# A change to a kernel

A Trainium2 kernel in Tile for eight cores. Each change is traced through the code before it is run; then its result is given, and at the end why.

## The inputs

From the reference program:

~~~python
D_MODEL = 2048
BATCH = 1
SEQ = 512
DEPTH = 1
D_MIX = D_MODEL
D_ATTN = D_MIX // 2
D_CONV = D_MIX - D_ATTN
ATTN_HEAD_DIM = 64
ATTN_VALUE_DIM = 2 * ATTN_HEAD_DIM
N_ATTN_HEADS = D_ATTN // ATTN_VALUE_DIM
QK_COLS = N_ATTN_HEADS * 2 * ATTN_HEAD_DIM
V_COLS = N_ATTN_HEADS * ATTN_VALUE_DIM
GLU_COLS = 2 * D_CONV
D_IN_PROJ = 2 * QK_COLS + V_COLS + GLU_COLS
CONV_WIDTH = 31
QUERY_BLOCK = 128
REL_BUCKETS = 32
REL_MAX_EXACT = REL_BUCKETS // 2
REL_MAX_DISTANCE = 128
PEER_HEADS = 8
PEER_N_KEYS = 128
PEER_N_EXPERTS = PEER_N_KEYS * PEER_N_KEYS
PEER_KEY_DIM = 256
PEER_HALF_DIM = PEER_KEY_DIM // 2
PEER_TOPK = 16
PEER_TOKEN_BLOCK = 128
LN_EPS = 1e-5
DEEPNORM_ALPHA = (2.0 * DEPTH) ** 0.25
DEEPNORM_BETA = (8.0 * DEPTH) ** -0.25
kernel_name = "hybrid_diffattn_conformer_peer_deepnorm"
_drawn_inputs = setup_float32
def setup_float32(seed: int = 0) -> dict:
    key = jax.random.key(0)
    ks = jax.random.split(key, 24)
    f32 = jnp.float32
    nrm = lambda k, shape: jax.random.normal(k, shape, f32)
    L = DEPTH
    return {
        "x": nrm(ks[0], (BATCH, SEQ, D_MODEL)),
        "w_in": nrm(ks[1], (L, D_MODEL, D_IN_PROJ)) * D_MODEL ** -0.5,
        "b_glu": 0.02 * nrm(ks[2], (L, GLU_COLS)),
        "conv_w": nrm(ks[3], (L, CONV_WIDTH, D_CONV)) * CONV_WIDTH ** -0.5,
        "conv_b": 0.02 * nrm(ks[4], (L, D_CONV)),
        "conv_ln_g": 1.0 + 0.02 * nrm(ks[5], (L, D_CONV)),
        "conv_ln_b": 0.02 * nrm(ks[6], (L, D_CONV)),
        "lambda_q1": 0.1 * nrm(ks[7], (L, ATTN_HEAD_DIM)),
        "lambda_k1": 0.1 * nrm(ks[8], (L, ATTN_HEAD_DIM)),
        "lambda_q2": 0.1 * nrm(ks[9], (L, ATTN_HEAD_DIM)),
        "lambda_k2": 0.1 * nrm(ks[10], (L, ATTN_HEAD_DIM)),
        "subln_g": 1.0 + 0.02 * nrm(ks[11], (L, ATTN_VALUE_DIM)),
        "rel_bias": 0.1 * nrm(ks[12], (REL_BUCKETS, N_ATTN_HEADS)),
        "w_out": nrm(ks[13], (L, D_MIX, D_MODEL)) * (D_MIX ** -0.5) * DEEPNORM_BETA,
        "ln1_g": 1.0 + 0.02 * nrm(ks[14], (L, D_MODEL)),
        "ln1_b": 0.02 * nrm(ks[15], (L, D_MODEL)),
        "peer_wq": nrm(ks[16], (L, D_MODEL, PEER_HEADS * PEER_KEY_DIM)) * D_MODEL ** -0.5,
        "peer_keys": nrm(ks[17], (L, PEER_HEADS, 2, PEER_N_KEYS, PEER_HALF_DIM)) * PEER_HALF_DIM ** -0.5,
        "peer_u": nrm(ks[18], (L, PEER_N_EXPERTS, D_MODEL)) * D_MODEL ** -0.5,
        "peer_v": nrm(ks[19], (L, PEER_N_EXPERTS, D_MODEL)) * DEEPNORM_BETA,
        "ln2_g": 1.0 + 0.02 * nrm(ks[20], (L, D_MODEL)),
        "ln2_b": 0.02 * nrm(ks[21], (L, D_MODEL)),
    }
def setup_float32(seed=0):
    import zlib
    import numpy as np
    out = dict(_drawn_inputs(seed))
    spreads = {}
    factors = {'b_glu': 2.91,
     'conv_ln_g': 2.832,
     'conv_ln_b': 3.117,
     'lambda_q2': 3.453,
     'lambda_k2': 5.172,
     'ln2_g': 8.247,
     'ln2_b': 7.945,
     'lambda_q1': 3.561,
     'lambda_k1': 4.627,
     'subln_g': 2.932}
    for name, (base, spread) in spreads.items():
        noise = np.random.default_rng([zlib.crc32(name.encode()), seed]).standard_normal(out[name].shape)
        drawn = base * np.exp(spread * noise) if base else spread * noise
        out[name] = __import__('jax').numpy.asarray(drawn.astype(out[name].dtype))
    for name, factor in factors.items():
        out[name] = (out[name] * factor).astype(out[name].dtype)
    return out
def setup_inputs():
    return {k: jnp.asarray(v).astype(jnp.bfloat16) for k, v in setup_float32(0).items()}
~~~

## The kernel

This version passes the check below. Parts that the changes do not touch are left out, as marked.

~~~python
import math
import numpy as np
from concourse import mybir
import concourse.bass as bass
from concourse.kernels.custom_comms.mesh import tile_mesh_allgather_device, tile_mesh_alltoall_device
C8 = ("core_a", "core_b", "hbm")
BF = mybir.dt.bfloat16
HF = mybir.dt.float16
F32 = mybir.dt.float32
U32 = mybir.dt.uint32
ALU = mybir.AluOpType
ACT = mybir.ActivationFunctionType
AX = mybir.AxisListType
ALPHA = 2.0 ** 0.25
EPS = 1e-5
NEG = -1e30
G8 = [list(range(8))]
N_PE_T = 2
MB = mybir.EngineType
def input_shard_spec():
    return {
        "conv_w": (None, None, C8),
# ... lines 23 to 32 left out
def _bucket_onehot():
    j = np.arange(640)
    dist = 511 - j
    n = np.maximum(dist, 1).astype(np.float32)
    large = 16 + (np.log(n / 16) / math.log(8.0) * 16 + 1e-4).astype(np.int32)
    large = np.minimum(large, 31)
    b = np.where(dist < 16, np.maximum(dist, 0), large)
    oh = np.zeros((33, 640), np.float32)
    oh[b, j] = 1.0
    oh[:32, dist < 0] = 0.0
    oh[32, dist < 0] = 1.0
    return oh
def kernel(tc, ins, outs):
    nc = tc.nc
    out = outs[0]
    f16 = np.float16
    c_ident = nc.inline_tensor(np.eye(128).astype(f16), name="c_ident")
    c_blk = nc.inline_tensor((np.kron(np.eye(16), np.ones((8, 8))) / 2048.0).astype(np.float32), name="c_blk")
    c_iota = nc.inline_tensor(np.tile(np.arange(128).astype(f16), (128, 1)), name="c_iota")
    c_iota16 = nc.inline_tensor(np.tile(np.tile(np.repeat(np.arange(16), 16), 2).astype(f16), (128, 1)), name="c_iotas")
    c_oh = nc.inline_tensor(_bucket_onehot().astype(f16), name="c_oh")
    sel = np.zeros((128, 136), f16)
    sel[np.arange(128), 7 + 8 * (np.arange(128) % 16)] = 1.0
    c_sel = nc.inline_tensor(sel, name="c_sel")
    pid = nc.sync.partition_id()
    pida = nc.scalar.partition_id()
    V, S, PE, PL = nc.vector, nc.scalar, nc.tensor, nc.gpsimd
    with (
        tc.sbuf_pool(name="persist", bufs=1) as pp,
        tc.psum_pool(name="psum", bufs=1) as psp,
        tc.tile_pool(name="dram", bufs=1, space=bass.MemoryType.DRAM) as dp,
        tc.manual_schedule(engines={MB.PE, MB.DVE, MB.Activation, MB.Pool, MB.SP}),
    ):
        NB = {"mm": 3, "tp": 2, "sm": 2, "g": 1}
        def bank(tag, shape=(128, 512), dt=F32):
            return psp.tile(list(shape), dt, name="b_" + tag, tag=tag, bufs=NB[tag])
        ut = [pp.tile([128, 16, 128], BF, name=f"ut{i}", tag=f"u{i}") for i in range(12)]
        he = pp.tile([128, 4, 16, 128], HF, name="he")
        q2 = pp.tile([128, 2, 512], HF, name="q2")
        x1T = pp.tile([128, 8, 2, 512], HF, name="x1T")
        wqs = pp.tile([128, 16, 256], BF, name="wqs")
        identb = pp.tile([128, 128], BF, name="identb")
        identh = pp.tile([128, 128], HF, name="identh")
        blk = pp.tile([128, 128], F32, name="blk")
        sel = pp.tile([128, 136], HF, name="sel")
        iota = pp.tile([128, 128], HF, name="iota")
        iota16 = pp.tile([128, 2, 16, 16], HF, name="iota16")
        gb = pp.tile([128, 4, 256], BF, name="gb")
        cst = pp.tile([128, 8], F32, name="cst")
        keysT = pp.tile([128, 2, 128], BF, name="keysT")
        yn = pp.tile([128, 4, 256], HF, name="yn")
        V.memset(cst[:, 0:8], -0.5)
        x1 = x1T[:].rearrange("p r b f -> p (r b) f")
        sps = {}
        wqp = {}
        def wq(h, b):
            for c in range(2):
                if b == 0:
                    wqp[h, c] = bank("mm")
                for r in range(8):
                    k = 2 * r + b
                    PE.matmul(wqp[h, c][:, 0:256], wqs[:, k, c * 128:(c + 1) * 128], x1[:, k, h * 256:(h + 1) * 256], start=(k == 0), stop=(k == 15))
                if b == 1:
                    S.activation(q2[:, c, h * 256:(h + 1) * 256], wqp[h, c][:, 0:256], ACT.Copy)
        def sub_scores(t):
            sps[t] = ps = bank("sm")
            for c in range(2):
                PE.matmul(ps[:, c * 128:(c + 1) * 128], q2[:, c, t * 128:(t + 1) * 128], keysT[:, c], start=True, stop=True)
        up = {}
        def umul(i, h=None, lo=0, hi=16):
            c = slice(0, 512) if h is None else slice(h * 256, h * 256 + 256)
            ts = slice(0, 4) if h is None else slice(2 * h, 2 * h + 2)
            n = c.stop - c.start
            if lo == 0:
                up[i, h] = bank("mm")
            ps = up[i, h]
            for k in range(lo, hi):
                PE.matmul(ps[:, 0:n], ut[i][:, k, :], x1[:, k, c], start=(k == 0), stop=(k == 15))
            if hi == 16:
                S.activation(he[:, ts, i, :], ps[:, 0:n].rearrange("p (t f) -> p t f", f=128), ACT.Gelu)
        with tc.sbuf_pool(name="ph1", bufs=1) as p1:
            xT = p1.tile([128, 16, 512], BF, name="xT")
            wsrc = ins["w_in"][0].rearrange("(k p) c -> p k c", p=128)
            offs = [4096, 3072, 0, 1024, 2048]
            w = [p1.tile([128, 16, 128], BF, name=f"w{i}", tag=f"w{i}") for i in range(5)]
            for t0, t1, lo, hi in ((0, 512, 0, 8), (0, 256, 8, 16), (256, 512, 8, 16)):
                nc.sync.dma_start_transpose(out=xT[:, lo:hi, t0:t1], in_=ins["x"][0, t0:t1, lo * 128:hi * 128])
            S.dma_start(out=identh[:], in_=c_ident[:, :])
            cwb = p1.tile([31, 128], BF, name="cwb")
            S.dma_start(out=cwb[:], in_=ins["conv_w"][0])
            vecs = p1.tile([128, 12], BF, name="vecs")
            vecf = p1.tile([128, 12], F32, name="vecf")
            def load_w(i, q, p):
                q.dma_start(out=w[i][:], in_=wsrc[:, :, bass.ds(p * 128 + offs[i], 128)])
# ... lines 127 to 130 left out
            for i in range(2, 5):
                load_w(i, nc.sync, pid)
            cbz = p1.tile([128, 128], BF, name="cbz")
            PL.memset(cbz[:], 0.0)
            PL.dma_start(out=cbz[0:1, :], in_=ins["conv_b"][:, :])
            rbr = p1.tile([32, 1], BF, name="rbr")
            PL.dma_start(out=rbr[:], in_=ins["rel_bias"][:, :])
            oh = p1.tile([33, 640], HF, name="oh")
            PL.dma_start(out=oh[:], in_=c_oh[:, :])
            lamv = p1.tile([64, 4], BF, name="lamv")
            for i, nm in enumerate(("lambda_q1", "lambda_k1", "lambda_q2", "lambda_k2")):
                PL.dma_start(out=lamv[:, i:i + 1], in_=ins[nm][0].unsqueeze(1))
            for i, nm in enumerate(("conv_ln_g", "conv_ln_b", "subln_g")):
                PL.dma_start(out=vecs[:, 3 + i:4 + i], in_=ins[nm][0, 0:128].unsqueeze(1))
            onerow = p1.tile([128, 128], BF, name="onerow")
            ones = p1.tile([128, 128], F32, name="ones")
            hp = p1.tile([128, 544], HF, name="hp")
            q0 = p1.tile([128, 512], HF, name="q0")
            q1 = p1.tile([128, 512], HF, name="q1")
            wo = p1.tile([128, 16, 256], BF, name="wo")
            xo = p1.tile([128, 4, 256], BF, name="xo")
            kraw = p1.tile([128, 2, 128], BF, name="kraw")
            kT = p1.tile([128, 512], HF, name="kT")
            rbx = p1.tile([33, 128], BF, name="rbx")
            cb = p1.tile([128, 640], BF, name="cb")
            cbd = dp.tile([128 * 640], BF, name="cbd")
            TB = p1.tile([128, 512], BF, name="TB")
            diag = p1.tile([128, 31, 64], BF, name="diag", tag="diag")
            dup = p1.tile([128, 64], HF, name="dup")
            convp = [p1.tile([128, 2, 256], HF, name=f"convp{h}") for h in range(2)]
            un = [p1.tile([128, 2048], BF, name=f"un{i}", tag=f"w{i + 2}") for i in range(N_PE_T)]
            def load_un(i, q=PL):
                q.dma_start(out=un[i][:], in_=ins["peer_u"][0, i * 128:(i + 1) * 128, :])
            uts = {}
            def u_transpose(i, tag):
                uts[i] = []
                for hh in range(2):
                    ptu = bank(tag, (128, 8, 128), BF)
                    uts[i].append(ptu)
                    for k in range(8):
                        kk = hh * 8 + k
                        PE.transpose(ptu[:, k], un[i][:, kk * 128:(kk + 1) * 128], identb[:])
            def u_evac(i):
                S.activation(ut[i][:, 0:8], uts[i][0][:], ACT.Copy)
                V.tensor_copy(out=ut[i][:, 8:16], in_=uts[i][1][:])
            def rstd(dst, var, eps):
                PL.tensor_scalar(out=dst, in0=var, scalar1=eps, scalar2=None, op0=ALU.add)
                PL.tensor_tensor(out=dst, in0=dst, in1=cst[:, 0:dst.shape[1]], op=ALU.pow)
            if True:
                V.memset(onerow[:], 0.0)
# ... lines 181 to 183 left out
                V.memset(rbx[32:33, :], NEG)
                PL.memset(q0[64:128, :], 0.0)
                PL.memset(q1[0:64, :], 0.0)
                V.tensor_copy(out=identb[:], in_=identh[:])
                pcw = bank("tp", (128, 32), BF)
                PE.transpose(pcw[:, 0:31], cwb[:], identb[0:31, 0:31])
                cwT = p1.tile([128, 31], F32, name="cwT")
                V.tensor_scalar(out=cwT[:], in0=pcw[:, 0:31], scalar1=0.5, scalar2=None, op0=ALU.mult)
                V.tensor_copy(out=rbx[0:32, :], in_=rbr[:].to_broadcast([32, 128]))
                for lo, n in ((0, 512), (512, 128)):
                    pb = bank("sm")
                    PE.matmul(pb[:, 0:n], rbx[:], oh[:, lo:lo + n], start=True, stop=True)
                    S.activation(cb[:, lo:lo + n], pb[:, 0:n], ACT.Copy)
                V.tensor_tensor(out=dup[:], in0=identh[:, 0:64], in1=identh[:, 64:128], op=ALU.add)
                for j in range(31):
                    V.tensor_scalar(out=diag[:, j], in0=dup[:], scalar1=cwT[:, j:j + 1], scalar2=None, op0=ALU.mult)
# ... lines 200 to 204 left out
                prod = p1.tile([64, 2], F32, name="prod")
                lv = lamv[:].rearrange("p (a b) -> p a b", b=2)
                V.tensor_tensor(out=prod[:].unsqueeze(2), in0=lv[:, :, 0:1], in1=lv[:, :, 1:2], op=ALU.mult)
                nc.sync.dma_start(out=cbd[:].rearrange("(p f) -> p f", p=128), in_=cb[:])
                wov = ins["w_out"][0].rearrange("(k p) c -> p k c", p=128)
                nc.sync.dma_start(out=wo[:, 8:16], in_=wov[:, 8:16])
                nc.sync.dma_start(out=TB[:], in_=cbd[127:127 + 639 * 128].rearrange("(p f) -> p f", f=639)[:, 0:512])
                nc.sync.dma_start(out=wo[:, 0:8], in_=wov[:, 0:8])
                nc.sync.dma_start(out=xo[:], in_=ins["x"][0].rearrange("(q p) d -> p q d", p=128)[:, :, bass.ds(pid * 256, 256)])
                for i, (nm, lo) in enumerate((("ln1_g", 0), ("ln1_g", 128), ("ln1_b", 0), ("ln1_b", 128))):
                    nc.sync.dma_start(out=vecs[:, 6 + i:7 + i], in_=ins[nm][0, bass.ds(pid * 256 + lo, 128)].unsqueeze(1))
                nc.sync.dma_start(out=kraw[:], in_=ins["peer_keys"][0, 0].rearrange("c n d -> n c d"))
                nc.sync.dma_start(out=wqs[:], in_=ins["peer_wq"][0].rearrange("(k p) c -> p k c", p=128))
                pga = [[bank("mm"), bank("mm")], [bank("mm"), bank("g")]]
                def ga(i, h, lo, hi):
                    for k in range(lo, hi):
                        PE.matmul(pga[h][i][:, 0:256], w[i][:, k, :], xT[:, k, h * 256:h * 256 + 256], start=(k == 0), stop=(k == 15))
                for i in range(2):
                    for h in range(2):
                        ga(i, h, 0, 8)
                for h in range(2):
                    for i in range(2):
                        ga(i, h, 8, 16)
                plam = bank("sm")
                PE.matmul(plam[:, 0:2], ones[0:64, :], prod[:], start=True, stop=True)
                def glu(h):
                    th = p1.tile([128, 256], F32, name="th", tag="th", bufs=2)
                    S.activation(th[:], pga[h][0][:, 0:256], ACT.Tanh, bias=vecf[:, 1:2], scale=0.5)
                    V.tensor_scalar(out=th[:], in0=th[:], scalar1=1.0, scalar2=None, op0=ALU.add)
                    V.scalar_tensor_tensor(out=hp[:, 30 + h * 256:286 + h * 256], in0=pga[h][1][:, 0:256], scalar=vecf[:, 0:1], in1=th[:], op0=ALU.add, op1=ALU.mult)
                elam = p1.tile([128, 2], F32, name="elam")
                nlam = p1.tile([128, 1], F32, name="nlam")
                def lam():
                    S.activation(elam[:], plam[:, 0:2], ACT.Exp)
                    V.tensor_tensor(out=nlam[:], in0=elam[:, 1:2], in1=elam[:, 0:1], op=ALU.subtract)
                    V.tensor_scalar(out=nlam[:], in0=nlam[:], scalar1=-0.2, scalar2=None, op0=ALU.add)
                pc = [None] * 2
                bs = [p1.tile([128, 2, 6], F32, name=f"bs{h}") for h in range(2)]
                bsa = [p1.tile([128, 8, 12], F32, name=f"bsa{h}") for h in range(2)]
                mvc = [p1.tile([128, 2, 2], F32, name=f"mvc{h}") for h in range(2)]
                rsc = [p1.tile([128, 2], F32, name=f"rsc{h}") for h in range(2)]
                mixc = [p1.tile([128, 8, 256], HF, name=f"mixc{h}") for h in range(2)]
# ... lines 247 to 257 left out
                def conv_e(h):
                    S.activation(convp[h][:, 0], pcm[h][0][:, 0:256], ACT.Copy)
                    V.tensor_copy(out=convp[h][:, 1], in_=pcm[h][1][:, 0:256])
                def conv_c(h):
                    pc[h] = bank("sm", (128, 2, 128))
                    for t in range(2):
                        PE.matmul(pc[h][:, t], onerow[:], cbz[:], start=True, stop=False)
                        for b in range(2):
                            PE.matmul(pc[h][:, t, b * 64:b * 64 + 64], convp[h][:, b, t * 128:t * 128 + 128], dup[:], start=False, stop=(b == 1))
                def conv_stats(h):
                    for t in range(2):
                        V.bn_stats(out=bs[h][:, t], in_=pc[h][:, t])
                    tile_mesh_allgather_device(tc, bsa[h][:], bs[h][:].rearrange("p t s -> p (t s)"), "R p f -> S p R f", replica_groups=G8)
                def conv_ln(h):
                    bsv = bsa[h][:].rearrange("p r (t s) -> p t r s", t=2)
                    for t in range(2):
                        V.bn_aggr(out=mvc[h][:, t], in_=bsv[:, t])
                    rstd(rsc[h][:], mvc[h][:, :, 1], EPS)
                zcs = {}
                def conv_z(h):
                    zcs[h] = zc = p1.tile([128, 2, 128], HF, name="zc", tag="zc", bufs=2)
                    for t in range(2):
                        V.tensor_scalar(out=zc[:, t], in0=pc[h][:, t], scalar1=mvc[h][:, t, 0:1], scalar2=rsc[h][:, t:t + 1], op0=ALU.subtract, op1=ALU.mult)
                def conv_t(h):
                    zcs[h] = zcs[h], bank("tp", (128, 2, 128), HF)
                    for t in range(2):
                        PE.transpose(zcs[h][1][:, t], zcs[h][0][:, t], identh[:])
                def conv_f(h):
                    ptc = zcs[h][1]
                    th2 = p1.tile([128, 256], F32, name="th2", tag="th", bufs=2)
                    zz = p1.tile([128, 256], F32, name="zz", tag="zz")
                    mixo = p1.tile([128, 256], HF, name="mixo", tag="mixo", bufs=2)
                    pcv = ptc[:].rearrange("p t f -> p (t f)")
                    S.activation(th2[:], pcv, ACT.Tanh, bias=vecf[:, 4:5], scale=vecf[:, 3:4])
                    S.activation(zz[:], pcv, ACT.Identity, bias=vecf[:, 4:5], scale=vecf[:, 3:4])
                    zcs[h] = th2, zz, mixo
                def conv_g(h):
                    th2, zz, mixo = zcs[h]
                    V.scalar_tensor_tensor(out=mixo[:], in0=th2[:], scalar=1.0, in1=zz[:], op0=ALU.add, op1=ALU.mult)
                    tile_mesh_allgather_device(tc, mixc[h][:], mixo[:], "R p f -> S p R f", replica_groups=G8)
                def proj(i, h, ps=None, lo=0, hi=16):
                    ps = ps or bank("mm")
                    for k in range(lo, hi):
                        PE.matmul(ps[:, 0:256], w[i][:, k, :], xT[:, k, h * 256:h * 256 + 256], start=(k == 0), stop=(k == 15))
                    return ps
                def qproj(h):
                    c = slice(h * 256, h * 256 + 256)
                    ps = proj(2, h, bank("g") if h else None)
                    S.activation(q0[0:64, c], ps[0:64, 0:256], ACT.Copy, scale=0.125)
                    S.activation(q1[64:128, c], ps[64:128, 0:256], ACT.Copy, scale=0.125)
                def kproj(h, ps=None, lo=0):
                    ps = proj(3, h, ps, lo)
                    S.activation(kT[:, h * 256:h * 256 + 256], ps[:, 0:256], ACT.Copy)
                vt = p1.tile([128, 4, 128], HF, name="vt")
                pvs = {}
                def vproj(h, t0=0, t1=2):
                    if t0 == 0:
                        pvs[h] = bank("g", (128, 2, 128))
                    pv = pvs[h]
                    for t in range(t0, t1):
                        for k in range(16):
                            PE.matmul(pv[:, t], xT[:, k, (2 * h + t) * 128:(2 * h + t + 1) * 128], w[4][:, k, :], start=(k == 0), stop=(k == 15))
                    if t1 == 2:
                        S.activation(vt[:, 2 * h:2 * h + 2], pv[:], ACT.Copy)
                pexp = [p1.tile([128, 2, 128 * (qb + 1)], HF, name=f"pexp{qb}") for qb in range(4)]
                PT = [p1.tile([128, 128 * (qb + 1)], HF, name=f"PT{qb}") for qb in range(4)]
                zsum = p1.tile([128, 4, 2], F32, name="zsum")
                nmx = p1.tile([128, 4, 2], F32, name="nmx")
                rz = p1.tile([128, 4], F32, name="rz")
                sc1 = p1.tile([128, 4], F32, name="sc1")
                ez = p1.tile([128, 4], F32, name="ez")
                ss = p1.tile([128, 4], F32, name="ss")
                mixa = [p1.tile([128, 8, 256], HF, name=f"mixa{h}") for h in range(2)]
                Ps = [None] * 4
                po = [None] * 2
                def score(qb):
                    n = 128 * (qb + 1)
                    for c, qc in ((0, q0), (1, q1)):
                        ps = bank("tp" if qb % 2 and c else "mm")
                        PE.matmul(ps[:, 0:n], qc[:, qb * 128:(qb + 1) * 128], kT[:, 0:n], start=True, stop=False)
                        PE.matmul(ps[:, 0:n], identb[:], TB[:, 512 - n:512], start=False, stop=True)
                        V.tensor_reduce(out=nmx[:, qb, c:c + 1], in_=ps[:, 0:n], axis=AX.X, op=ALU.max, negate=True)
                        S.activation(pexp[qb][:, c], ps[:, 0:n], ACT.Exp, bias=nmx[:, qb, c:c + 1], accum_out=zsum[:, qb, c:c + 1])
                def att_p(qb):
                    sl = slice(qb, qb + 1)
                    V.reciprocal(out=rz[:, sl], in_=zsum[:, qb, 1:2])
                    V.scalar_tensor_tensor(out=sc1[:, sl], in0=zsum[:, qb, 0:1], scalar=nlam[:, 0:1], in1=rz[:, sl], op0=ALU.mult, op1=ALU.mult)
                    V.scalar_tensor_tensor(out=ez[:, sl], in0=zsum[:, qb, 0:1], scalar=EPS, in1=zsum[:, qb, 0:1], op0=ALU.mult, op1=ALU.mult)
                    P = p1.tile([128, 512], HF, name="P", tag="P", bufs=2)
                    V.scalar_tensor_tensor(out=P[:, 0:128 * (qb + 1)], in0=pexp[qb][:, 1], scalar=sc1[:, sl], in1=pexp[qb][:, 0], op0=ALU.mult, op1=ALU.add)
                    Ps[qb] = P
                def att_t(qb):
                    n = 128 * (qb + 1)
                    pt = bank("tp", (128, 512), HF)
                    for kb in range(qb + 1):
                        PE.transpose(pt[:, kb * 128:(kb + 1) * 128], Ps[qb][:, kb * 128:(kb + 1) * 128], identh[:])
                    if qb == 3:
                        S.activation(PT[qb][:], pt[:, 0:n], ACT.Copy)
                    else:
                        V.tensor_copy(out=PT[qb][:], in_=pt[:, 0:n])
                def att_b(qb):
                    if qb % 2 == 0:
                        po[qb // 2] = bank("sm", (128, 2, 128))
                    p_ = po[qb // 2][:, qb % 2]
                    for kb in range(qb + 1):
                        PE.matmul(p_, PT[qb][:, kb * 128:(kb + 1) * 128], vt[:, kb], start=(kb == 0), stop=(kb == qb))
                def att_s(h):
                    hs = slice(2 * h, 2 * h + 2)
                    for qb in (2 * h, 2 * h + 1):
                        junk = p1.tile([128, 128], F32, name="junk", tag="junk", bufs=2)
                        S.activation(junk[:], po[h][:, qb % 2], ACT.Square, accum_out=ss[:, qb:qb + 1])
                    V.scalar_tensor_tensor(out=ss[:, hs], in0=ss[:, hs], scalar=1.0 / 128, in1=ez[:, hs], op0=ALU.mult, op1=ALU.add)
                    PL.tensor_tensor(out=ss[:, hs], in0=ss[:, hs], in1=cst[:, 0:2], op=ALU.pow)
                def att_c(h):
                    pt2 = bank("tp", (128, 2, 128), HF)
                    for qb in (2 * h, 2 * h + 1):
                        on = p1.tile([128, 128], HF, name="on", tag="on", bufs=2)
                        V.tensor_scalar(out=on[:], in0=po[h][:, qb % 2], scalar1=ss[:, qb:qb + 1], scalar2=None, op0=ALU.mult)
                        PE.transpose(pt2[:, qb % 2], on[:], identh[:])
                    mo = p1.tile([128, 256], HF, name="mo", tag="mo", bufs=2)
                    V.tensor_scalar(out=mo[:], in0=pt2[:].rearrange("p a b -> p (a b)"), scalar1=vecf[:, 5:6], scalar2=None, op0=ALU.mult)
                    tile_mesh_allgather_device(tc, mixa[h][:], mo[:], "R p f -> S p R f", replica_groups=G8)
                y = p1.tile([128, 4, 256], F32, name="y")
                bs2 = p1.tile([128, 4, 6], F32, name="bs2")
                mv1 = p1.tile([128, 4, 2], F32, name="mv1")
                rs1 = p1.tile([128, 4], F32, name="rs1")
                x1o = [p1.tile([128, 2, 256], HF, name=f"x1o{h}") for h in range(2)]
                bsa2 = [p1.tile([128, 8, 12], F32, name=f"bsa2{h}") for h in range(2)]
                pw = [None] * 4
                def wout_c(t, lo=0, hi=8):
                    if lo == 0:
                        pw[t] = bank("g" if t in (0, 3) else "mm")
                    for k in range(lo, hi):
                        PE.matmul(pw[t][:, 0:256], mixc[t // 2][:, k, (t % 2) * 128:(t % 2 + 1) * 128], wo[:, 8 + k, :], start=(k == 0), stop=False)
                def wout_a(t):
                    for k in range(8):
                        PE.matmul(pw[t][:, 0:256], mixa[t // 2][:, k, (t % 2) * 128:(t % 2 + 1) * 128], wo[:, k, :], start=False, stop=(k == 7))
                    V.scalar_tensor_tensor(out=y[:, t], in0=pw[t][:, 0:256], scalar=1.0 / ALPHA, in1=xo[:, t], op0=ALU.mult, op1=ALU.add)
                    V.bn_stats(out=bs2[:, t], in_=y[:, t])
                def ln1_stats(h):
                    tile_mesh_allgather_device(tc, bsa2[h][:], bs2[:, 2 * h:2 * h + 2].rearrange("p t s -> p (t s)"), "R p f -> S p R f", replica_groups=G8, stream="second" if h else None)
                def ln1_a(h):
                    bv = bsa2[h][:].rearrange("p r (t s) -> p t r s", t=2)
                    for t in (2 * h, 2 * h + 1):
                        V.bn_aggr(out=mv1[:, t], in_=bv[:, t % 2])
                    rstd(rs1[:, 2 * h:2 * h + 2], mv1[:, 2 * h:2 * h + 2, 1], EPS / (ALPHA * ALPHA))
# ... lines 404 to 413 left out
                def keys_t():
                    for c in range(2):
                        pk_ = bank("tp", (128, 128), BF)
                        PE.transpose(pk_[:], kraw[:, c], identb[:])
                        S.activation(keysT[:, c], pk_[:], ACT.Copy)
# ... lines 419 to 494 left out
                umul(0, 0, 8, 16)
                PL.dma_start(out=iota[:], in_=c_iota[:, :])
                PL.dma_start(out=iota16[:], in_=c_iota16[:, :].rearrange("p (c a b) -> p c a b", c=2, a=16))
                PL.dma_start(out=blk[:], in_=c_blk[:, :])
                PL.dma_start(out=sel[:], in_=c_sel[:, :])
                for i, nm in enumerate(("ln2_g", "ln2_b", "ln1_g", "ln1_b")):
                    PL.dma_start(out=gb[:, i], in_=ins[nm][0].rearrange("(c f) -> c f", c=8).partition_broadcast(16))
                for i in range(1, N_PE_T):
                    umul(i, 0)
        with tc.sbuf_pool(name="ph2", bufs=1, reuse_waits="tile") as p2:
            ut += [p2.tile([128, 16, 128], BF, name=f"ut{i}") for i in range(12, 16)]
            iotaX = p2.tile([128, 128, 16], HF, name="iotaX")
            vv = []
            def load_v(i):
                t_ = p2.tile([128, 2048], BF, name=f"vv{i}") if i < 4 else pp.tile([128, 2048], BF, name=f"vv{i}", tag=f"u{i - 4}")
                PL.dma_start(out=t_[:], in_=ins["peer_v"][0, i * 128:(i + 1) * 128, :])
                vv.append(t_)
            pkrs = {}
            def topk(t):
                ps = sps[t]
                def tl(shape, dt, name):
                    return p2.tile(shape, dt, name=name, tag=name, bufs=2)
# ... lines 517 to 519 left out
                for c in range(2):
                    sl = ps[:, c * 128:(c + 1) * 128]
                    V.max(out=v12[:, c, 0:8], in_=sl)
                    V.match_replace(out=s2t[:, c], in_to_replace=v12[:, c, 0:8], in_values=sl, imm_value=-3e38)
# ... lines 524 to 526 left out
                cand = tl([128, 16, 16], F32, "cand")
                V.tensor_tensor(out=cand[:], in0=v12[:, 0].unsqueeze(2).to_broadcast([128, 16, 16]), in1=v12[:, 1].unsqueeze(1).to_broadcast([128, 16, 16]), op=ALU.add)
                sc = tl([128, 16], F32, "sc")
                ci = tl([128, 16], U32, "ci")
# ... lines 531 to 540 left out
                S.activation(ee[:, 0], sc[:], ACT.Tanh, bias=nm[:, 0:1], scale=0.5)
                V.tensor_scalar(out=ee[:, 1], in0=ee[:, 0], scalar1=-1.0, scalar2=1.0, op0=ALU.mult, op1=ALU.add)
                V.reciprocal(out=ee[:, 1], in_=ee[:, 1])
                V.scalar_tensor_tensor(out=ee[:, 0], in0=ee[:, 0], scalar=1.0, in1=ee[:, 1], op0=ALU.add, op1=ALU.mult, accum_out=nm[:, 1:2])
                V.reciprocal(out=nm[:, 0:1], in_=nm[:, 1:2])
                pkr = tl([128, 3, 16], HF, "pkr")
                V.tensor_scalar(out=pkr[:, 0], in0=ee[:, 0], scalar1=nm[:, 0:1], scalar2=1.0 / ALPHA, op0=ALU.mult, op1=ALU.mult)
                ab = tl([128, 2, 16], U32, "ab")
                V.tensor_scalar(out=ab[:, 0], in0=ci[:], scalar1=4, scalar2=None, op0=ALU.logical_shift_right)
# ... lines 550 to 554 left out
                V.tensor_tensor(out=eq[:], in0=eq[:], in1=i12[:].unsqueeze(3).to_broadcast([128, 2, 16, 16]), op=ALU.mult)
                with nc.allow_low_precision(reason="one nonzero term per sum, an integer below 128"):
                    V.tensor_reduce(out=pkr[:, 1:3], in_=eq[:].rearrange("p c a k -> p c k a"), axis=AX.X, op=ALU.add)
                pkrs[t] = pkr
            def send(t):
                pt3 = bank("tp", (128, 128), HF)
                PE.transpose(pt3[0:48, :], pkrs[t][:].rearrange("p c k -> p (c k)"), identh[:])
                pkt = p2.tile([48, 128], HF, name="pkt", tag="pkt", bufs=4)
                S.activation(pkt[:], pt3[0:48, :], ACT.Copy)
                pr = p2.tile([128, 3, 16], HF, name="pr", tag="pr", bufs=4)
                tile_mesh_alltoall_device(tc, pr[:], pkt[:].rearrange("q (s j) -> q s j", s=8), "R (c k) S j -> S (R k) c j", sizes={"c": 3}, replica_groups=G8)
                prs[t] = pr
            def onehots(t):
                pr = prs[t]
                def bc(c):
                    return pr[:, c].unsqueeze(1).to_broadcast([128, 128, 16])
                A = p2.tile([128, 128, 16], HF, name="A", tag="A", bufs=1)
                B = p2.tile([128, 128, 16], HF, name="B", tag="B", bufs=1)
                V.tensor_tensor(out=B[:], in0=iotaX[:], in1=bc(2), op=ALU.is_equal)
                V.tensor_tensor(out=A[:], in0=iotaX[:], in1=bc(1), op=ALU.is_equal)
                V.tensor_tensor(out=A[:], in0=A[:], in1=bc(0), op=ALU.mult)
                oneh[t] = (A, B, p2.tile([128, 8, 16, 16], HF, name="gs", tag="gs", bufs=2))
            def gmat(t, j4):
                A, B, gs = oneh[t]
                pgm = bank(("tp", "tp", "g", "sm")[j4])
                for jj in range(4):
                    PE.matmul(pgm[:, jj * 128:(jj + 1) * 128], B[:, :, j4 * 4 + jj], A[:, :, j4 * 4 + jj], start=True, stop=True)
                S.activation(gs[:].rearrange("p s i t -> p (s i) t")[:, :, j4 * 4:(j4 + 1) * 4], pgm[:].rearrange("p (t c) -> p c t", t=4), ACT.Copy)
            def gsend(t):
                gs = oneh[t][2]
                gr = p2.tile([128, 8, 256], HF, name="gr", tag="gr", bufs=4)
                tile_mesh_alltoall_device(tc, gr[:], gs[:].rearrange("p s i t -> p s (i t)"), replica_groups=G8)
                grs[t] = gr
            grs = {}
            oneh = {}
            prs = {}
            xr = p2.tile([128, 4, 256], HF, name="xr")
            if True:
                tile_mesh_alltoall_device(tc, xr[:], yn[:], "R (S a) q f -> S (a R) q f", replica_groups=G8)
                for i in range(N_PE_T, 16):
                    nc.sync.dma_start_transpose(out=ut[i][:], in_=ins["peer_u"][0, i * 128:(i + 1) * 128, :])
                topk(0)
                wq(1, 0)
# ... lines 598 to 628 left out
                    if t < 3:
                        onehots(t + 1)
                        umul(10 + 2 * t)
                for t in range(4):
                    V.tensor_tensor(out=xr[:, t], in0=xr[:, t], in1=gb[:, 2], op=ALU.mult)
                    V.tensor_tensor(out=xr[:, t], in0=xr[:, t], in1=gb[:, 3], op=ALU.add)
            def gate(t):
                hv = he[:, t].rearrange("p i (r j) -> p i r j", r=8)
                gv = grs[t][:].rearrange("p r (i j) -> p i r j", i=16)
                for q in range(4):
                    qs = slice(q * 4, q * 4 + 4)
                    V.tensor_tensor(out=hv[:, qs], in0=hv[:, qs], in1=gv[:, qs], op=ALU.mult)
            parts = {}
            def vmul(t, d4):
                if d4 == 0:
                    parts[t] = p2.tile([128, 2048], HF, name="part", tag="part", bufs=2)
                part = parts[t]
                ps = bank("mm")
                for i in range(16):
                    PE.matmul(ps[:], he[:, t, i, :], vv[i][:, d4 * 512:(d4 + 1) * 512], start=(i == 0), stop=(i == 15))
                if d4 % 2 == 0:
                    S.activation(part[:, d4 * 512:(d4 + 1) * 512], ps[:], ACT.Copy)
                else:
                    V.tensor_copy(out=part[:, d4 * 512:(d4 + 1) * 512], in_=ps[:])
            def vmul_half(t, c):
                part = parts[t]
                ps = bank("mm")
                lo = c * 256
                for i in range(16):
                    PE.matmul(ps[:, 0:256], he[:, t, i, :], vv[i][:, lo:lo + 256], start=(i == 0), stop=(i == 15))
                V.tensor_copy(out=part[:, lo:lo + 256], in_=ps[:, 0:256])
            zs = {}
            def reduce(t):
                rec = p2.tile([128, 8, 256], HF, name="rec", tag="gs", bufs=2)
                tile_mesh_alltoall_device(tc, rec[:], parts[t][:].rearrange("p (c f) -> p c f", c=8), "R (S a) c f -> S (a c) R f", replica_groups=G8)
                z = p2.tile([128, 256], F32, name="z", tag="z", bufs=2)
                sz = p2.tile([128, 4], F32, name="sz", tag="sz", bufs=2)
                r1 = p2.tile([128, 4, 256], F32, name="r1", tag="r1")
                V.tensor_tensor(out=r1[:], in0=rec[:, 0:4], in1=rec[:, 4:8], op=ALU.add)
                V.tensor_tensor(out=r1[:, 0:2], in0=r1[:, 0:2], in1=r1[:, 2:4], op=ALU.add)
                V.tensor_tensor(out=r1[:, 0], in0=r1[:, 0], in1=r1[:, 1], op=ALU.add)
                V.scalar_tensor_tensor(out=z[:], in0=r1[:, 0], scalar=1.0, in1=xr[:, t], op0=ALU.mult, op1=ALU.add, accum_out=sz[:, 0:1])
                zq = p2.tile([128, 256], F32, name="zq", tag="zq", bufs=2)
                S.activation(zq[:], z[:], ACT.Square, accum_out=sz[:, 1:2])
                zs[t] = (z, sz)
            tail = {}
            def tail_begin():
                tail["rec"] = p2.tile([128, 2048], HF, name="rec3", tag="gs", bufs=2)
                tail["pz"] = [bank("sm"), bank("g")]
                for b in range(2):
                    PE.matmul(tail["pz"][b][:, 0:128], identh[:], xr[:, 3, b * 128:(b + 1) * 128], start=True, stop=False)
            def tail_send(c0, c1):
                cs = slice(c0 * 256, c1 * 256)
                tile_mesh_alltoall_device(tc, tail["rec"][:, cs], parts[3][:, cs], "R (S a) f -> S (R a) f", replica_groups=G8)
            def tail_sum(c0, c1):
                for c in range(c0, c1):
                    for b in range(2):
                        lo = c * 256 + b * 128
                        PE.matmul(tail["pz"][b][:, 0:128], sel[:, 7 - c:135 - c], tail["rec"][:, lo:lo + 128], start=False, stop=(c == 7))
            def tail_stats():
                z = p2.tile([128, 256], F32, name="z", tag="z", bufs=2)
                sz = p2.tile([128, 4], F32, name="sz", tag="sz", bufs=2)
                zq = p2.tile([128, 256], F32, name="zq", tag="zq", bufs=2)
                for b in range(2):
                    cs = slice(b * 128, b * 128 + 128)
                    V.tensor_scalar(out=z[:, cs], in0=tail["pz"][b][:, 0:128], scalar1=1.0, scalar2=None, op0=ALU.mult, op1=ALU.add, accum_out=sz[:, 2 * b:2 * b + 1])
                    b1 = 1 - b
                    cs = slice(b1 * 128, b1 * 128 + 128)
                    S.activation(zq[:, cs], tail["pz"][b1][:, 0:128], ACT.Square, accum_out=sz[:, 2 * b1 + 1:2 * b1 + 2])
                zs[3] = (z, sz)
            def ln2(t):
                z, sz = zs[t]
                pst = bank("tp")
                n = 2 if t < 3 else 4
                PE.matmul(pst[:, 0:n], blk[:], sz[:, 0:n], start=True, stop=True)
                mv = p2.tile([128, 4], F32, name="mv", tag="mv", bufs=2)
                V.tensor_copy(out=mv[:, 0:2], in_=pst[:, 0:2])
                if t == 3:
                    V.tensor_tensor(out=mv[:, 0:2], in0=mv[:, 0:2], in1=pst[:, 2:4], op=ALU.add)
                V.tensor_tensor(out=mv[:, 2:3], in0=mv[:, 0:1], in1=mv[:, 0:1], op=ALU.mult)
                V.scalar_tensor_tensor(out=mv[:, 2:3], in0=mv[:, 1:2], scalar=EPS / (ALPHA * ALPHA), in1=mv[:, 2:3], op0=ALU.add, op1=ALU.subtract)
                PL.tensor_tensor(out=mv[:, 3:4], in0=mv[:, 2:3], in1=cst[:, 0:1], op=ALU.pow)
                zn = p2.tile([128, 256], F32, name="zn", tag="zn", bufs=2)
                V.scalar_tensor_tensor(out=zn[:], in0=z[:], scalar=mv[:, 0:1], in1=gb[:, 0], op0=ALU.subtract, op1=ALU.mult)
                fz = p2.tile([128, 256], BF, name="fz", tag="fz", bufs=2)
                V.scalar_tensor_tensor(out=fz[:], in0=zn[:], scalar=mv[:, 3:4], in1=gb[:, 1], op0=ALU.mult, op1=ALU.add)
                fo = p2.tile([128, 8, 256], BF, name="fo", tag="fo", bufs=2)
                od = out[0, t * 128:(t + 1) * 128, :].rearrange("(r a) (c f) -> (a c) r f", r=8, c=8)
                for j, ps_ in enumerate((slice(0, 128),)):
                    tile_mesh_allgather_device(tc, fo[ps_], fz[ps_], "R p f -> S p R f", replica_groups=G8)
                    (S if j else nc.sync).dma_start(out=od[ps_], in_=fo[ps_])
            if True:
                gate(0)
                for t in range(4):
                    for d4 in range(4):
                        if d4 == 1 and t > 0:
                            reduce(t - 1)
                        if d4 == 2 and t > 0:
                            ln2(t - 1)
                        if t == 3 and d4 == 3:
                            tail_begin()
                            tail_send(0, 6)
                            vmul_half(3, 6)
                            tail_send(6, 7)
                            tail_sum(0, 6)
                            vmul_half(3, 7)
                            tail_send(7, 8)
                            tail_sum(6, 8)
                            tail_stats()
                            ln2(3)
                            break
                        vmul(t, d4)
                        if d4 == 1 and t < 3:
                            gate(t + 1)
~~~

## The check

Each version is built for the chip and then run in the instruction-level simulator with its race detector on. The run must end, and the outputs must be finite and agree with the reference within bounds. A version can fail by a data race, a semaphore race, a deadlock, NaN or inf, wrong values, a read of memory that it has not written, or a refusal by the build. The simulator fills memory that was never written with NaN and refuses most reads of bytes that still belong to an earlier tile. Tile gives a tile its slot at its first write; tiles of one tag take their slots in the order in which the code first writes them, while other ready work may be reordered; a deadlock over slots is found when the kernel is built.

## Change 1, to the kernel above

~~~diff
--- before.py
+++ after.py
@@ -51,8 +51,8 @@
     c_iota = nc.inline_tensor(np.tile(np.arange(128).astype(f16), (128, 1)), name="c_iota")
     c_iota16 = nc.inline_tensor(np.tile(np.tile(np.repeat(np.arange(16), 16), 2).astype(f16), (128, 1)), name="c_iotas")
     c_oh = nc.inline_tensor(_bucket_onehot().astype(f16), name="c_oh")
-    sel = np.zeros((128, 136), f16)
-    sel[np.arange(128), 7 + 8 * (np.arange(128) % 16)] = 1.0
+    sel = np.zeros((128, 70), f16)
+    sel[np.arange(128), 5 + 8 * (np.arange(128) % 8) + 2 * (np.arange(128) // 64)] = 1.0
     c_sel = nc.inline_tensor(sel, name="c_sel")
     pid = nc.sync.partition_id()
     pida = nc.scalar.partition_id()
@@ -74,7 +74,7 @@
         identb = pp.tile([128, 128], BF, name="identb")
         identh = pp.tile([128, 128], HF, name="identh")
         blk = pp.tile([128, 128], F32, name="blk")
-        sel = pp.tile([128, 136], HF, name="sel")
+        sel = pp.tile([128, 70], HF, name="sel")
         iota = pp.tile([128, 128], HF, name="iota")
         iota16 = pp.tile([128, 2, 16, 16], HF, name="iota16")
         gb = pp.tile([128, 4, 256], BF, name="gb")
@@ -650,13 +650,6 @@
                     S.activation(part[:, d4 * 512:(d4 + 1) * 512], ps[:], ACT.Copy)
                 else:
                     V.tensor_copy(out=part[:, d4 * 512:(d4 + 1) * 512], in_=ps[:])
-            def vmul_half(t, c):
-                part = parts[t]
-                ps = bank("mm")
-                lo = c * 256
-                for i in range(16):
-                    PE.matmul(ps[:, 0:256], he[:, t, i, :], vv[i][:, lo:lo + 256], start=(i == 0), stop=(i == 15))
-                V.tensor_copy(out=part[:, lo:lo + 256], in_=ps[:, 0:256])
             zs = {}
             def reduce(t):
                 rec = p2.tile([128, 8, 256], HF, name="rec", tag="gs", bufs=2)
@@ -673,70 +666,104 @@
                 zs[t] = (z, sz)
             tail = {}
             def tail_begin():
+                tail["part"] = p2.tile([128, 2048], HF, name="part3", tag="part", bufs=2)
                 tail["rec"] = p2.tile([128, 2048], HF, name="rec3", tag="gs", bufs=2)
-                tail["pz"] = [bank("sm"), bank("g")]
-                for b in range(2):
-                    PE.matmul(tail["pz"][b][:, 0:128], identh[:], xr[:, 3, b * 128:(b + 1) * 128], start=True, stop=False)
-            def tail_send(c0, c1):
-                cs = slice(c0 * 256, c1 * 256)
-                tile_mesh_alltoall_device(tc, tail["rec"][:, cs], parts[3][:, cs], "R (S a) f -> S (R a) f", replica_groups=G8)
-            def tail_sum(c0, c1):
-                for c in range(c0, c1):
+                tail["sz"] = [p2.tile([128, 4], F32, name=f"szt{u}") for u in range(2)]
+                for u in range(2):
+                    V.memset(tail["sz"][u][:], 0.0)
+            def tail_mul(u, q):
+                ps = bank("mm")
+                for i in range(16):
+                    hv = he[:, 3, i, :].rearrange("p (r u a) -> p u r a", u=2, a=8)[:, u]
+                    for j in range(2):
+                        lo = (2 * q + j) * 512
+                        PE.matmul(ps[j * 64:j * 64 + 64, :], hv, vv[i][:, lo:lo + 512], start=(i == 0), stop=(i == 15))
+                lo = u * 1024 + q * 512
+                S.activation(tail["part"][:, lo:lo + 256], ps[:, 0:256], ACT.Copy)
+                V.tensor_copy(out=tail["part"][:, lo + 256:lo + 512], in_=ps[:, 256:512])
+            def tail_send(u, q0, q1):
+                cs = slice(u * 1024 + q0 * 512, u * 1024 + q1 * 512)
+                halves = [(tail["rec"][j * 64:j * 64 + 64, cs], tail["part"][j * 64:j * 64 + 64, cs]) for j in range(2)]
+                with tc.collective(replica_groups=G8, shared_outs=[o for o, _ in halves], sems=1) as cc:
+                    (recv,) = cc.sems
+                    inc = 0
+                    for o, i_ in halves:
+                        inc += cc.remote_dma_broadcast_einops(o, i_, remote_sem=recv, rearrange="R (S a) f -> S (R a) f")
+                    cc.wait_inc(recv, inc, acquire=[o for o, _ in halves])
+            def tail_sum(u, q):
+                us = slice(u * 64, u * 64 + 64)
+                if q == 0:
+                    tail["pz"] = [bank("sm"), bank("g")]
                     for b in range(2):
-                        lo = c * 256 + b * 128
-                        PE.matmul(tail["pz"][b][:, 0:128], sel[:, 7 - c:135 - c], tail["rec"][:, lo:lo + 128], start=False, stop=(c == 7))
-            def tail_stats():
+                        PE.matmul(tail["pz"][b][us, 0:128], identh[:, us], xr[:, 3, b * 128:(b + 1) * 128], start=True, stop=False)
+                for c2 in range(2):
+                    x0 = 5 - 4 * q - c2
+                    for b in range(2):
+                        lo = u * 1024 + q * 512 + c2 * 256 + b * 128
+                        PE.matmul(tail["pz"][b][us, 0:128], sel[:, x0:x0 + 64], tail["rec"][:, lo:lo + 128], start=False, stop=(q == 1 and c2 == 1))
+            def tail_ln(u):
+                us = slice(u * 64, u * 64 + 64)
+                pz, sz = tail["pz"], tail["sz"][u]
                 z = p2.tile([128, 256], F32, name="z", tag="z", bufs=2)
-                sz = p2.tile([128, 4], F32, name="sz", tag="sz", bufs=2)
                 zq = p2.tile([128, 256], F32, name="zq", tag="zq", bufs=2)
                 for b in range(2):
                     cs = slice(b * 128, b * 128 + 128)
-                    V.tensor_scalar(out=z[:, cs], in0=tail["pz"][b][:, 0:128], scalar1=1.0, scalar2=None, op0=ALU.mult, op1=ALU.add, accum_out=sz[:, 2 * b:2 * b + 1])
+                    V.tensor_scalar(out=z[us, cs], in0=pz[b][us, 0:128], scalar1=1.0, scalar2=None, op0=ALU.mult, op1=ALU.add, accum_out=sz[us, 2 * b:2 * b + 1])
                     b1 = 1 - b
                     cs = slice(b1 * 128, b1 * 128 + 128)
-                    S.activation(zq[:, cs], tail["pz"][b1][:, 0:128], ACT.Square, accum_out=sz[:, 2 * b1 + 1:2 * b1 + 2])
-                zs[3] = (z, sz)
+                    S.activation(zq[us, cs], pz[b1][us, 0:128], ACT.Square, accum_out=sz[us, 2 * b1 + 1:2 * b1 + 2])
+                pst = bank("tp")
+                PE.matmul(pst[:, 0:4], blk[:], sz[:], start=True, stop=True)
+                mv = p2.tile([128, 4], F32, name="mv", tag="mv", bufs=2)
+                V.tensor_copy(out=mv[us, 0:2], in_=pst[us, 0:2])
+                V.tensor_tensor(out=mv[us, 0:2], in0=mv[us, 0:2], in1=pst[us, 2:4], op=ALU.add)
+                V.tensor_tensor(out=mv[us, 2:3], in0=mv[us, 0:1], in1=mv[us, 0:1], op=ALU.mult)
+                V.scalar_tensor_tensor(out=mv[us, 2:3], in0=mv[us, 1:2], scalar=EPS / (ALPHA * ALPHA), in1=mv[us, 2:3], op0=ALU.add, op1=ALU.subtract)
+                PL.tensor_tensor(out=mv[us, 3:4], in0=mv[us, 2:3], in1=cst[us, 0:1], op=ALU.pow)
+                ln2_out(3, z, mv, us)
+            def ln2_out(t, z, mv, us):
+                zn = p2.tile([128, 256], F32, name="zn", tag="zn", bufs=2)
+                V.scalar_tensor_tensor(out=zn[us], in0=z[us], scalar=mv[us, 0:1], in1=gb[us, 0], op0=ALU.subtract, op1=ALU.mult)
+                fz = p2.tile([128, 256], BF, name="fz", tag="fz", bufs=2)
+                V.scalar_tensor_tensor(out=fz[us], in0=zn[us], scalar=mv[us, 3:4], in1=gb[us, 1], op0=ALU.mult, op1=ALU.add)
+                fo = p2.tile([128, 8, 256], BF, name="fo", tag="fo", bufs=2)
+                tile_mesh_allgather_device(tc, fo[us], fz[us], "R p f -> S p R f", replica_groups=G8)
+                od = out[0, t * 128:(t + 1) * 128, :].rearrange("(r a) (c f) -> (a c) r f", r=8, c=8)
+                nc.sync.dma_start(out=od[us], in_=fo[us])
             def ln2(t):
                 z, sz = zs[t]
                 pst = bank("tp")
-                n = 2 if t < 3 else 4
-                PE.matmul(pst[:, 0:n], blk[:], sz[:, 0:n], start=True, stop=True)
+                PE.matmul(pst[:, 0:2], blk[:], sz[:, 0:2], start=True, stop=True)
                 mv = p2.tile([128, 4], F32, name="mv", tag="mv", bufs=2)
-                V.tensor_copy(out=mv[:, 0:2], in_=pst[:, 0:2])
-                if t == 3:
-                    V.tensor_tensor(out=mv[:, 0:2], in0=mv[:, 0:2], in1=pst[:, 2:4], op=ALU.add)
+                V.tensor_copy(out=mv[:, 0:1], in_=pst[:, 0:1])
                 V.tensor_tensor(out=mv[:, 2:3], in0=mv[:, 0:1], in1=mv[:, 0:1], op=ALU.mult)
-                V.scalar_tensor_tensor(out=mv[:, 2:3], in0=mv[:, 1:2], scalar=EPS / (ALPHA * ALPHA), in1=mv[:, 2:3], op0=ALU.add, op1=ALU.subtract)
+                V.scalar_tensor_tensor(out=mv[:, 2:3], in0=pst[:, 1:2], scalar=EPS / (ALPHA * ALPHA), in1=mv[:, 2:3], op0=ALU.add, op1=ALU.subtract)
                 PL.tensor_tensor(out=mv[:, 3:4], in0=mv[:, 2:3], in1=cst[:, 0:1], op=ALU.pow)
-                zn = p2.tile([128, 256], F32, name="zn", tag="zn", bufs=2)
-                V.scalar_tensor_tensor(out=zn[:], in0=z[:], scalar=mv[:, 0:1], in1=gb[:, 0], op0=ALU.subtract, op1=ALU.mult)
-                fz = p2.tile([128, 256], BF, name="fz", tag="fz", bufs=2)
-                V.scalar_tensor_tensor(out=fz[:], in0=zn[:], scalar=mv[:, 3:4], in1=gb[:, 1], op0=ALU.mult, op1=ALU.add)
-                fo = p2.tile([128, 8, 256], BF, name="fo", tag="fo", bufs=2)
-                od = out[0, t * 128:(t + 1) * 128, :].rearrange("(r a) (c f) -> (a c) r f", r=8, c=8)
-                for j, ps_ in enumerate((slice(0, 128),)):
-                    tile_mesh_allgather_device(tc, fo[ps_], fz[ps_], "R p f -> S p R f", replica_groups=G8)
-                    (S if j else nc.sync).dma_start(out=od[ps_], in_=fo[ps_])
+                ln2_out(t, z, mv, slice(0, 128))
             if True:
                 gate(0)
-                for t in range(4):
+                for t in range(3):
                     for d4 in range(4):
                         if d4 == 1 and t > 0:
                             reduce(t - 1)
                         if d4 == 2 and t > 0:
                             ln2(t - 1)
-                        if t == 3 and d4 == 3:
-                            tail_begin()
-                            tail_send(0, 6)
-                            vmul_half(3, 6)
-                            tail_send(6, 7)
-                            tail_sum(0, 6)
-                            vmul_half(3, 7)
-                            tail_send(7, 8)
-                            tail_sum(6, 8)
-                            tail_stats()
-                            ln2(3)
-                            break
                         vmul(t, d4)
-                        if d4 == 1 and t < 3:
+                        if d4 == 1:
                             gate(t + 1)
+                tail_begin()
+                tail_mul(0, 0)
+                reduce(2)
+                tail_mul(0, 1)
+                ln2(2)
+                tail_send(0, 0, 2)
+                tail_mul(1, 0)
+                tail_sum(0, 0)
+                tail_sum(0, 1)
+                tail_ln(0)
+                tail_send(1, 0, 1)
+                tail_mul(1, 1)
+                tail_sum(1, 0)
+                tail_send(1, 1, 2)
+                tail_sum(1, 1)
+                tail_ln(1)
~~~

### Trace

1. The hunks, in order.
   - `sel` (numpy constant and tile) goes from 136 to 70 columns, with index `5 + 8*(p%8) + 2*(p//64)`.
   - `vmul_half` is removed.
   - `tail_begin` makes `part3` (tag `part`), `rec3` (tag `gs`) and two `szt` tiles.
   - `tail_mul` uses bank `mm`; `tail_send` becomes a hand-written collective with one semaphore; `tail_sum` uses banks `sm` and `g` per half.
   - `tail_ln` uses bank `tp`; `ln2_out` is split off; `ln2` reads `pst` directly for the second moment.
   - The driver loop runs t = 0..2, then a fixed tail sequence for u = 0, 1.

2. Bounds of `sel`. The largest index is 5 + 56 + 2 = 63. `x0 = 5 - 4*q - c2` runs 5, 4, 1, 0, so the slices end at 69, 68, 65 and 64, all within 70. The load `PL.dma_start(out=sel[:], in_=c_sel[:, :])` now has 70 on both sides.

3. Token mapping. `rearrange("p (r u a) -> p u r a", u=2, a=8)[:, u]` gives 8 × 8 = 64 columns; column r*8+a is token 16r + 8u + a. Row j*64 + r*8 + a of `part3` therefore holds that token, with `vv` columns (2q+j)*512 onward. The rearrange `"R (S a) f -> S (R a) f"` on 64 rows sends S = r, and core S receives at j*64 + R*8 + a. The sum over R must leave one row per (a, chunk).

4. Does the selector hit the right row? Row p = j*64 + R*8 + a has its one at 5 + 8a + 2j, so in the slice from x0 it lies at 8a + 2j + 4q + c2. The chunk at `lo = u*1024 + q*512 + c2*256` is `vv` column q*1024 + j*512 + c2*256, which is chunk 4q + 2j + c2. For q=0, j=1, c2=1, a=3 this gives 27 = 8*3 + 3; for q=1, j=1, c2=1, a=7 it gives 63. The target row within `us` is 8a + c. `xr` was laid out by `"S (a R) q f"`, row a*8 + c, with a = 8u + a'. `identh[:, us]` picks rows 64u onward, so the two line up. The output view `"(r a) (c f) -> (a c) r f"` sliced by `us` agrees.

5. Two accumulation groups in one `mm` bank. In `tail_mul` the order is i=0 j=0 (start, rows 0-63), i=0 j=1 (start, rows 64-127), then i=1 for each. Does the second start erase the bits of the first? The Trainium skill, PSUM — Partial Sum Buffer, says a start clears the bank only over the 32-partition quadrants it writes; rows 64-127 are quadrants 2 and 3. The first group keeps its bits. Both groups use K=128, so only the column tile differs, which that page permits in one bank. Output start 64 with M = 64 is a legal column position.

6. Evacuation reads one bank from ScalarE (`ps[:, 0:256]`) and VectorE (`ps[:, 256:512]`). Is that a collision? Tile serializes two engines on one bank within a tensor, so an edge stands between them. All 128 rows and 512 columns were written, and the destinations `lo:lo+256`, `lo+256:lo+512` are disjoint.

7. Slots of `part`. parts[0], parts[1], parts[2], `part3`: the last takes the slot of parts[1], whose reader `reduce(1)` stands in the t=2 trip before the tail. No wait points forward.

8. Slots of `gs`. `tail_begin` calls tile() for `rec3` before `reduce(2)` calls it for its `rec`, but the slot goes by first write: `reduce(2)` comes before `tail_send(0, 0, 2)`. The order of writes is rec(0), rec(1), rec(2), rec3; rec3 takes rec(1)'s slot, whose reads precede it on VectorE.

9. PSUM tags. For u=0, `[bank("sm"), bank("g")]`; for u=1 the other `sm` and again the single `g`. That second first-write waits for `tail_ln(0)` to read `g`. `tail_ln(0)` precedes `tail_sum(1, 0)` and needs `tail_sum(0, 1)` and the `tp` bank, which `ln2(2)` releases. `tail["pz"]` is rebound only after `tail_ln(0)` was traced. There is no cycle.

10. The in-order VectorE queue: copy of `tail_mul(0,0)`, then `reduce(2)` waiting for its exchange, then the copy of `tail_mul(0,1)`. The exchange needs parts[2], complete after t=2. `ln2(2)`'s matmul waits on `sz` from `reduce(2)`, whose inputs are earlier. Progress is forward on every core, and all eight run the same sequence.

11. `tail_send`. `inc` sums both returns and `cc.wait_inc(recv, inc, acquire=...)` waits for the whole, so no partial count is used. Sends of columns 0:1024, 1024:1536, 1536:2048 are disjoint, and `tail_sum(0, *)` reads columns below 1024. `tail_sum(1,0)` reads 1024:1536, after its send. The helper's body is not printed, so only its use can be followed.

12. Unwritten memory. `blk` is multiplied by all of `sz[:]`; the half outside `us` is filled by `V.memset(tail["sz"][u][:], 0.0)` and columns 0..3 in `us` are written by both engines. `mv[us, 0:2]` is written before reading. `z`, `zn`, `fz`, `fo` are read only on `us`. In `ln2`, column 1 of `mv` is no longer written and no longer read.

13. Operands. In `ln2`, `in0=pst[:, 1:2]` with `in1=mv` has one PSUM tensor input, which is legal; likewise `mv` plus `pst[us, 2:4]`. SBUF pairs `z[us]`/`gb[us, 0]` and `mv[us]`/`cst[us]` start at the same partition, so the quadrant hazard does not arise. GpSimd touches SBUF only.

14. Statistics: each `sz` holds sum and square per 128-column half, and `pst` columns 0:2 plus 2:4 give mean and second moment over 2048, the 8 rows of one token lying inside one `blk` block. `he[:, 3]` is ready: `gate(3)` runs at t=2, d4=1.

15. Space: `sel` shrinks by 132 bytes a partition and two 16-byte tiles are added, 32 bytes each when padded.

16. Weighing: no fault was found. The riskiest new access is the read of `tail["rec"]` in `tail_sum` after two-part receives; `cc.wait_inc(recv, inc, acquire=...)` closes it. What remains open is the helper's acceptance of two slices of one tile, and of a stepped 8 × 8 stationary operand, by the builder. The forecast is that the version passes.

Verdict before the run: it passes the check (chance of passing: 80 in 100).

### Result

The version was refused by the build.

~~~text
AssertionError: matmul: the stationary operand (lhsT) lowers to [[8192, 128], [16, 8], [1, 8]], which must be a [K, M] pattern with exactly one free dimension (got 3 dims including the partition dim); slice or rearrange lhsT so its free dims merge (the compiler back end: "RHS AP can only have one free dimension")
~~~

## Trying a fix

The message rejects a stationary operand `[[8192, 128], [16, 8], [1, 8]]`. 8192 is the row of `he` (4 * 16 * 128) over 128 partitions; 16 and 1 are the steps of r and a in `he[:, 3, i, :].rearrange("p (r u a) -> p u r a", u=2, a=8)[:, u]`. Eight runs of 8 stand 16 apart, so r and a cannot merge. Step 16 named this acceptance only as open. `tail_mul` set the refusal off; the other printed stationary operands have one free dimension. A repair can supply the same 64 tokens in the same order, contiguously. `gate(3)` already rewrites them, so it can store them as (u r a). `he[:, 0]` can take them: its last readers are the `vmul(0, d4)` calls, and `gate(3)` runs after `vmul(2, 1)`. Splitting by token parity would instead scatter the rows that `us` selects.

~~~diff
--- before.py
+++ after.py
@@ -638,5 +638,10 @@
                 for q in range(4):
                     qs = slice(q * 4, q * 4 + 4)
-                    V.tensor_tensor(out=hv[:, qs], in0=hv[:, qs], in1=gv[:, qs], op=ALU.mult)
+                    if t < 3:
+                        V.tensor_tensor(out=hv[:, qs], in0=hv[:, qs], in1=gv[:, qs], op=ALU.mult)
+                    else:
+                        for u in range(2):
+                            ho = he[:, 0, qs, u * 64:u * 64 + 64].rearrange("p i (r a) -> p i r a", a=8)
+                            V.tensor_tensor(out=ho, in0=hv[:, qs, :, u * 8:u * 8 + 8], in1=gv[:, qs, :, u * 8:u * 8 + 8], op=ALU.mult)
             parts = {}
             def vmul(t, d4):
@@ -675,5 +680,5 @@
                 ps = bank("mm")
                 for i in range(16):
-                    hv = he[:, 3, i, :].rearrange("p (r u a) -> p u r a", u=2, a=8)[:, u]
+                    hv = he[:, 0, i, u * 64:u * 64 + 64]
                     for j in range(2):
                         lo = (2 * q + j) * 512
~~~

The stationary operand becomes 64 adjacent columns, one free dimension, and column r*8+a still holds token 16r+8u+a. Each new product has at most three free dimensions, and no tile is added. The write into `he[:, 0]` waits only for earlier matmuls, so no wait points forward. The remaining risk is what the refusal hid: the hand-written collective over two row slices of one tile, and the interleaved groups in one bank. Chance of passing: 77 in 100.

The patched version passed the check.

The run confirms the cause: the build now takes the operand, and the hand-written collective and the interleaved groups passed too. The patched version was not run on a chip. The patch cures the fault and keeps every part of the change; `gate(3)` becomes eight products instead of four. "waits only for earlier matmuls" is too narrow: the products also wait, as before, for the exchange into `grs[3]`.

## Why change 1 failed

The deciding rule comes from the message: without DoubleRow, as here, lhsT must be a [K, M] pattern with exactly one free dimension. A count of M = 64 columns is not enough; their steps must merge into one. Before the change, `vmul` and `vmul_half` passed `he[:, t, i, :]`, a single contiguous run of 128, so the token order inside a row of `he` never reached the build as a second dimension.

On a chip. The build refuses this version, so no program exists and nothing reaches a chip.

The trace in hindsight. Step 13, headed operands, checked VectorE's PSUM inputs, SBUF start partitions and GpSimd's memory, but not the new `PE.matmul` operands. Step 3 had written "gives 8 × 8 = 64 columns" and counted the columns without setting down their steps. Step 5 took M = 64 as given and checked the written-bits, K and the output position, which hold, but not the operand's steps.

Step 16 named "a stepped 8 × 8 stationary operand" as open, then left it and forecast a pass. Writing out `(r u a)` with u fixed would have shown two steps that do not collapse. `B[:, :, j4 * 4 + jj]` in `gmat`, which the build accepts, is the useful comparison: it is strided too, yet with a single step of 16 and a count of 128.

Step 16 also ranked the `tail["rec"]` read as riskiest; the `acquire=` list covers that read. Step 11 said that `cc.wait_inc` itself waits. By default the call only declares the count and executes nothing; this core's later accesses to the buffers in `acquire=` wait for the whole of it. Step 9 named the wrong release of `tp`: the tag has two banks, `ln2(2)` holds one, and `tail_ln(0)` takes the other, which `ln2(1)` had used. The refusal does not turn on either.

To carry over. When a change slices or rearranges the stationary operand of a matmul without DoubleRow, write its access pattern as [step, count] pairs and check that the free dimensions merge into one; a single positive stride, as in `gmat`, is accepted, two unmergeable ones are refused by the build.
